# A change to a kernel

A Trainium2 kernel in Tile for eight cores. Each change is traced through the code before it is run; then its result is given, and at the end why.

## The reference

~~~python
import jax, jax.numpy as jnp
from jax import lax
import numpy as np
D_MODEL = 1024
BATCH = 1
SEQ = 1024
DEPTH = 2
N_HEADS = D_MODEL // 128
QK_NOPE_DIM = 64
QK_ROPE_DIM = 32
QK_HEAD_DIM = QK_NOPE_DIM + QK_ROPE_DIM
V_HEAD_DIM = 64
ATTN_WIDTH = N_HEADS * V_HEAD_DIM
Q_LORA_RANK = D_MODEL // 4
KV_LORA_RANK = D_MODEL // 4
ROPE_THETA = 10000.0
Q_BLOCK = 128
FOURIER_WIDTH = D_MODEL // 2
FOURIER_GROUP_DIM = 128
N_FOURIER_GROUPS = FOURIER_WIDTH // FOURIER_GROUP_DIM
N_BRANCHES = 2
NORM_EPS = 1e-6
IN_WIDTH = (Q_LORA_RANK + KV_LORA_RANK + QK_ROPE_DIM + ATTN_WIDTH
            + 2 * FOURIER_WIDTH + N_BRANCHES * D_MODEL)
kernel_name = "hybrid_mla_fourier_gated_encoder"
def _rms_norm(x, g):
    xf = x.astype(jnp.float32)
    y = xf * lax.rsqrt(jnp.mean(xf * xf, axis=-1, keepdims=True) + NORM_EPS)
    return (y * g.astype(jnp.float32)).astype(x.dtype)
def _rope_tables(seq_len, dtype):
    half = QK_ROPE_DIM // 2
    inv_freq = ROPE_THETA ** (-jnp.arange(half, dtype=jnp.float32) / half)
    pos = jnp.arange(seq_len, dtype=jnp.float32)
    ang = pos[:, None] * inv_freq[None, :]
    return jnp.cos(ang).astype(dtype), jnp.sin(ang).astype(dtype)
def _apply_rope(x, cos, sin):
    half = QK_ROPE_DIM // 2
    x1, x2 = x[..., :half], x[..., half:]
    c, s = cos[:, None, :], sin[:, None, :]
    return jnp.concatenate([x1 * c - x2 * s, x2 * c + x1 * s], axis=-1)
def _split_in(p):
    sizes = [Q_LORA_RANK, KV_LORA_RANK, QK_ROPE_DIM, ATTN_WIDTH,
             FOURIER_WIDTH, FOURIER_WIDTH, D_MODEL]
    idx = []
    acc = 0
    for s in sizes:
        acc += s
        idx.append(acc)
    return jnp.split(p, idx, axis=-1)
def _bidirectional_attention(q, k, v):
    b, h, s, dk = q.shape
    nb = s // Q_BLOCK
    scale = QK_HEAD_DIM ** -0.5
    qb = q.reshape(b, h, nb, Q_BLOCK, dk).transpose(2, 0, 1, 3, 4)
    def one_block(q_blk):
        sc = jnp.einsum('bhqd,bhkd->bhqk', q_blk, k).astype(jnp.float32) * scale
        p = jax.nn.softmax(sc, axis=-1)
        return jnp.einsum('bhqk,bhkd->bhqd', p.astype(v.dtype), v)
    o = lax.map(one_block, qb)
    return o.transpose(1, 2, 0, 3, 4).reshape(b, h, s, V_HEAD_DIM)
def _mla_branch(c_q, c_kv, k_pe, q_latent_g, kv_latent_g, w_uq, w_ukv,
                q_head_g, k_head_g, cos, sin):
    b, s, _ = c_q.shape
    q = (_rms_norm(c_q, q_latent_g) @ w_uq).reshape(b, s, N_HEADS, QK_HEAD_DIM)
    kv = (_rms_norm(c_kv, kv_latent_g) @ w_ukv).reshape(b, s, N_HEADS, QK_NOPE_DIM + V_HEAD_DIM)
    k_nope, v = kv[..., :QK_NOPE_DIM], kv[..., QK_NOPE_DIM:]
    k_pe_h = jnp.broadcast_to(k_pe[:, :, None, :], (b, s, N_HEADS, QK_ROPE_DIM))
    k = jnp.concatenate([k_nope, k_pe_h], axis=-1)
    q = _rms_norm(q, q_head_g)
    k = _rms_norm(k, k_head_g)
    q = jnp.concatenate([q[..., :QK_NOPE_DIM], _apply_rope(q[..., QK_NOPE_DIM:], cos, sin)], axis=-1)
    k = jnp.concatenate([k[..., :QK_NOPE_DIM], _apply_rope(k[..., QK_NOPE_DIM:], cos, sin)], axis=-1)
    o = _bidirectional_attention(q.transpose(0, 2, 1, 3), k.transpose(0, 2, 1, 3),
                                 v.transpose(0, 2, 1, 3))
    return o.transpose(0, 2, 1, 3).reshape(b, s, ATTN_WIDTH)
def _fourier_branch(u):
    b, s, _ = u.shape
    ug = u.astype(jnp.float32).reshape(b, s, N_FOURIER_GROUPS, FOURIER_GROUP_DIM)
    f = jnp.real(jnp.fft.fft2(ug, axes=(1, 3), norm='ortho'))
    return f.reshape(b, s, FOURIER_WIDTH).astype(u.dtype)
def setup_float32(seed: int = 0) -> dict:
    key = jax.random.key(0)
    ks = jax.random.split(key, 14)
    L, D = DEPTH, D_MODEL
    def nrm(k, shape, fan_in):
        return jax.random.normal(k, shape, jnp.float32) * fan_in ** -0.5
    def gain(k, shape):
        return 1.0 + 0.05 * jax.random.normal(k, shape, jnp.float32)
    return {
        "x": jax.random.normal(ks[0], (BATCH, SEQ, D), jnp.float32),
        "norm_g": gain(ks[1], (L, D)),
        "w_in": nrm(ks[2], (L, D, IN_WIDTH), D),
        "q_latent_g": gain(ks[3], (L, Q_LORA_RANK)),
        "kv_latent_g": gain(ks[4], (L, KV_LORA_RANK)),
        "w_uq": nrm(ks[5], (L, Q_LORA_RANK, N_HEADS * QK_HEAD_DIM), Q_LORA_RANK),
        "w_ukv": nrm(ks[6], (L, KV_LORA_RANK, N_HEADS * (QK_NOPE_DIM + V_HEAD_DIM)), KV_LORA_RANK),
        "q_head_g": gain(ks[7], (L, QK_HEAD_DIM)),
        "k_head_g": gain(ks[8], (L, QK_HEAD_DIM)),
        "w_attn_proj": nrm(ks[9], (L, ATTN_WIDTH, D), ATTN_WIDTH),
        "w_fourier_proj": nrm(ks[10], (L, FOURIER_WIDTH, D), FOURIER_WIDTH),
        "b_merge": 0.1 * jax.random.normal(ks[11], (L, N_BRANCHES, D), jnp.float32),
        "w_out": nrm(ks[12], (L, D, D), D) * (2 * DEPTH) ** -0.5,
    }
def reference_float32(x, norm_g, w_in, q_latent_g, kv_latent_g, w_uq, w_ukv, q_head_g,
              k_head_g, w_attn_proj, w_fourier_proj, b_merge, w_out):
    _, s, _ = x.shape
    cos, sin = _rope_tables(s, x.dtype)
    for l in range(DEPTH):
        h = _rms_norm(x, norm_g[l])
        p = h @ w_in[l]
        c_q, c_kv, k_pe, z_a, u_f, z_f, g_a, g_f = _split_in(p)
        o_a = _mla_branch(c_q, c_kv, k_pe, q_latent_g[l], kv_latent_g[l], w_uq[l], w_ukv[l],
                          q_head_g[l], k_head_g[l], cos, sin)
        y_a = (o_a * jax.nn.silu(z_a)) @ w_attn_proj[l]
        y_f = (_fourier_branch(u_f) * jax.nn.silu(z_f)) @ w_fourier_proj[l]
        m = (jax.nn.sigmoid(g_a + b_merge[l, 0]) * y_a
             + jax.nn.sigmoid(g_f + b_merge[l, 1]) * y_f)
        x = x + m @ w_out[l]
    return x
_drawn_inputs = setup_float32
def setup_float32(seed=0):
    import zlib
    import numpy as np
    out = dict(_drawn_inputs(seed))
    spreads = {}
    factors = {'norm_g': 4.523,
     'q_latent_g': 8.0,
     'kv_latent_g': 8.0,
     'w_uq': 3.629,
     'w_ukv': 3.277,
     'q_head_g': 8.0,
     'k_head_g': 8.0,
     'w_attn_proj': 3.274,
     'b_merge': 8.0}
    for name, (base, spread) in spreads.items():
        noise = np.random.default_rng([zlib.crc32(name.encode()), seed]).standard_normal(out[name].shape)
        drawn = base * np.exp(spread * noise) if base else spread * noise
        out[name] = __import__('jax').numpy.asarray(drawn.astype(out[name].dtype))
    for name, factor in factors.items():
        out[name] = (out[name] * factor).astype(out[name].dtype)
    return out
def setup_inputs():
    return {k: jnp.asarray(v).astype(jnp.bfloat16) for k, v in setup_float32(0).items()}
def reference(**inputs):
    out = reference_float32(**{k: v.astype(jnp.float32) for k, v in inputs.items()})
    return jax.tree.map(lambda v: v.astype(jnp.bfloat16), out)
~~~

## The kernel

This version passes the check below. Parts that the changes do not touch are left out, as marked.

~~~python
from collections import deque
import numpy as np
from concourse import mybir
import concourse.bass as bass
BF = mybir.dt.bfloat16
F32 = mybir.dt.float32
F16 = mybir.dt.float16
FR = mybir.dt.float32r
AF = mybir.ActivationFunctionType
OP = mybir.AluOpType
AX = mybir.AxisListType
GROUPS = [list(range(8))]
EPS = 1e-6
QK_SCALE = 96.0 ** -0.5
def input_shard_spec():
    return {}
def _tables():
    n = np.arange(128)
    t1 = np.zeros((128, 8, 16, 2))
    for r in range(8):
        k2 = r + 8 * np.arange(16)
        a = 2 * np.pi * np.outer(n, k2) / 128
        t1[:, r, :, 0] = np.cos(a)
        t1[:, r, :, 1] = -np.sin(a)
    t1 = t1.reshape(128, 256) / np.sqrt(128)
    a = 2 * np.pi * np.outer(n, n) / 128
    c, s = np.cos(a) / np.sqrt(128), np.sin(a) / np.sqrt(128)
    t2 = np.concatenate([c, -s, s, c], axis=1)
    tw = np.zeros((8, 128, 2, 128))
    for pid in range(8):
        for j1 in range(8):
            for q in range(16):
                k = pid + 8 * q + 128 * np.arange(8)
                th = 2 * np.pi * j1 * k / 1024
                cols = q + 16 * np.arange(8)
                tw[pid, j1 * 16 + q, 0, cols] = np.cos(th)
                tw[pid, j1 * 16 + q, 1, cols] = np.sin(th)
    tw *= 0.5 / np.sqrt(8)
    inv = 10000.0 ** (-np.arange(16) / 16.0)
    cs = np.zeros((8, 128, 64))
    for pid in range(8):
        ang = ((8 * n + pid)[:, None] * inv[None]).astype(np.float64)
        cs[pid] = np.concatenate([np.cos(ang), np.cos(ang), np.sin(ang), np.sin(ang)], axis=1)
    eye = np.eye(128)
    t16 = np.concatenate([t1, t2], axis=1).astype(np.float16)
    e32 = eye.astype(np.float32)
    return t16, tw.reshape(8, 128, 256).astype(np.float16), cs.astype(np.float32), e32
def kernel(tc, ins, outs):
    nc = tc.nc
    T16, TW, CS, E32 = _tables()
    t16_d = nc.inline_tensor(T16, name="t16_c")
    tw_d = nc.inline_tensor(TW, name="tw_c")
    cs_d = nc.inline_tensor(CS, name="cs_c")
    e32_d = nc.inline_tensor(E32, name="e32_c")
    pid = nc.sync.partition_id()
    ACT, DVE, POOL, PE = nc.scalar, nc.vector, nc.gpsimd, nc.tensor
# ... lines 57 to 63 left out
    ):
        def psW(name, shape=(128, 512), dt=F32):
            return pp.tile(list(shape), dt, name=name, tag="W", bufs=2)
        def psS(name, shape=(128, 512), dt=F32):
            return pp.tile(list(shape), dt, name=name, tag="S", bufs=2)
        def psT(name, shape=(128, 512), dt=F32):
            return pp.tile(list(shape), dt, name=name, tag="T", bufs=2)
        def psO(name, shape=(128, 512), dt=F32):
            return pp.tile(list(shape), dt, name=name, tag="O", bufs=2)
        ACT.preload_act_table_set("natural_log_exp_and_others")
        xrow = cst.tile([128, 1024], BF, name="xrow")
# ... lines 75 to 78 left out
        e32 = cst.tile([128, 128], F32, name="e32")
        ACT.dma_start(out=e32[:], in_=e32_d[:, :])
        vec = cst.tile([48, 128], BF, name="vec")
        ACT.dma_start(out=vec[0:16, :], in_=ins["norm_g"].rearrange("l (k p) -> (l k) p", p=128))
        ACT.dma_start(out=vec[16:48, :], in_=ins["b_merge"].rearrange("l b (k p) -> (l b k) p", p=128))
        vec2 = cst.tile([4, 96], BF, name="vec2")
        ACT.dma_start(out=vec2[0:2, :], in_=ins["q_head_g"][:, :])
        ACT.dma_start(out=vec2[2:4, :], in_=ins["k_head_g"][:, :])
        gh = cst.tile([128, 2, 2, 32], BF, name="gh")
        ACT.dma_start(out=gh[:, 0, :, :], in_=ins["q_head_g"][:, 64:96].unsqueeze(0).broadcast_to([128, 2, 32]))
        ACT.dma_start(out=gh[:, 1, :, :], in_=ins["k_head_g"][:, 64:96].unsqueeze(0).broadcast_to([128, 2, 32]))
        W = [{}, {}]
        def load_lat(l):
            w = W[l]["lat"] = wp.tile([128, 8, 544], BF, name="w_lat")
            src = ins["w_in"][l].rearrange("(k p) c -> p k c", p=128)
            for i in range(8):
                nc.sync.dma_start(out=w[:, i, :], in_=src[:, i, 0:544])
        def load_up(l):
            w = W[l]["ukv"] = wp.tile([128, 2, 1024], BF, name="w_ukv")
            src = ins["w_ukv"][l].rearrange("(k p) c -> p k c", p=128)
            for i in range(2):
                nc.sync.dma_start(out=w[:, i, :], in_=src[:, i, :])
            w = W[l]["uq"] = wp.tile([128, 2, 768], BF, name="w_uq")
            src = ins["w_uq"][l].rearrange("(k p) c -> p k c", p=128)
            for i in range(2):
                nc.sync.dma_start(out=w[:, i, :], in_=src[:, i, :])
# ... lines 105 to 107 left out
        def load_ring(l, nm):
            if nm in ("fp", "ap"):
                w = wgp.tile([128, 4, 1024], BF, name="w_" + nm, tag="g")
# ... lines 111 to 114 left out
            else:
                w = wgp.tile([128, 8, 512], BF, name="w_" + nm, tag="g")
# ... lines 117 to 120 left out
            W[l][nm] = w
        def refill(done=0):
            ring["free"] += done
            while ring["next"] < len(items) and ring["free"] > 0:
                if items[ring["next"]] == (1, "u"):
                    load_lat(1)
                    load_up(1)
                load_ring(*items[ring["next"]])
                ring["next"] += 1
                ring["free"] -= 1
        load_lat(0)
        gl = cst.tile([128, 2, 512], BF, name="gl")
        for l in range(2):
            ACT.dma_start(out=gl[:, l, 0:256], in_=ins["q_latent_g"][l:l + 1, :].broadcast_to([128, 256]))
            ACT.dma_start(out=gl[:, l, 256:512], in_=ins["kv_latent_g"][l:l + 1, :].broadcast_to([128, 256]))
        cs = cst.tile([128, 64], F32, name="cs")
        nc.sync.dma_start(out=cs[:], in_=cs_d[bass.ds(pid, 1)].rearrange("o r d -> (o r) d"))
        load_up(0)
        t16 = cst.tile([128, 768], F16, name="t16")
        ACT.dma_start(out=t16[:], in_=t16_d[:, :])
        tw = cst.tile([128, 256], F16, name="tw")
        nc.sync.dma_start(out=tw[:], in_=tw_d[bass.ds(pid, 1)].rearrange("o r d -> (o r) d"))
# ... lines 143 to 146 left out
        idb = cst.tile([128, 128], BF, name="idb")
        DVE.tensor_copy(idb[:], e32[:])
        idr = cst.tile([128, 128], FR, name="idr")
        DVE.tensor_copy(idr[:], e32[:])
        id2r = cst.tile([128, 128], FR, name="id2r")
        DVE.tensor_scalar_mul(id2r[:], e32[:], 2.0)
        negi = cst.tile([128, 128], BF, name="negi")
        DVE.tensor_scalar_mul(negi[:], e32[:], -1.0)
        onesb = cst.tile([128, 2], BF, name="onesb")
        DVE.memset(onesb[:], 1.0)
        ones16 = cst.tile([128, 128], F16, name="ones16")
        POOL.memset(ones16[:], 1.0)
        epst = cst.tile([128, 1], F32, name="epst")
        POOL.memset(epst[:], EPS)
        nmp = cst.tile([128, 8, 128], BF, name="nmp")
        POOL.memset(nmp[:], 0.0)
        va = cst.tile([128, 8, 128], F16, name="va")
        POOL.memset(va[:, :, 64:128], 2.0)
        recvK = cst.tile([128, 8, 128], FR, name="recvK")
        recvQ = [cst.tile([128, 8, 64], FR, name="recvQ%d" % h) for h in range(2)]
        recvO = [cst.tile([64, 8, 64], F16, name="recvO%d" % h) for h in range(2)]
        recvFV = cst.tile([128, 8, 16, 12], F16, name="recvFV")
        DVE.tensor_copy(recvK[96:97, :, :], ones16[96:97, :].unsqueeze(1).broadcast_to([1, 8, 128]))
        x_ps = psS("x_ps", (128, 8, 128), BF)
        for k in range(8):
            PE.transpose(x_ps[:, k, :], xrow[:, 128 * k:128 * k + 128], idb[:])
        vT_ps = psT("vT_ps", (128, 1024), BF)
        PE.transpose(vT_ps[:, 0:48], vec[:, :], idb[0:48, 0:48])
        vT = cst.tile([128, 48], F32, name="vT")
        DVE.tensor_copy(vT[:], vT_ps[:, 0:48])
        hb = cst.tile([128, 32], F32, name="hb")
        DVE.tensor_scalar_mul(hb[:], vT[:, 16:48], 0.5)
        xT = sb.tile([128, 8, 128], F32, name="xT", bufs=2)
        filler = deque()
        def fill(n=1):
            for _ in range(n):
                if filler:
                    filler.popleft()()
        tabs = []
        def head_tables():
            h_ps = psT("h_ps", (128, 1024), BF)
            PE.transpose(h_ps[0:96, 0:4], vec2[:, :], idb[0:4, 0:4])
            hg = cst.tile([96, 4], F32, name="hg")
            DVE.tensor_copy(hg[:], h_ps[0:96, 0:4])
            gqk = cst.tile([96, 2], F32, name="gqk")
            DVE.memset(gqk[64:96, :], 1.0)
            DVE.tensor_tensor(gqk[0:64, :], hg[0:64, 0:2], hg[0:64, 2:4], op=OP.mult)
            for l in range(2):
                tq = cst.tile([128, 64], F32, name="tq_%d" % l)
                tk = cst.tile([128, 64], F32, name="tk_%d" % l)
                for i in range(2):
                    POOL.tensor_tensor(tk[:, 32 * i:32 * i + 32], cs[:, 32 * i:32 * i + 32], gh[:, 1, l, :], op=OP.mult)
                    POOL.tensor_tensor(tq[:, 32 * i:32 * i + 32], cs[:, 32 * i:32 * i + 32], gh[:, 0, l, :], op=OP.mult)
                tabs.append((gqk, tq, tk))
        with tc.manual_schedule(engines={mybir.EngineType.PE, mybir.EngineType.Activation}):
            for l in range(2):
                w = W[l]
                gT = vT[:, 8 * l:8 * l + 8]
                hi = sb.tile([128, 8, 128], BF, name="hi")
                lo = sb.tile([128, 8, 128], BF, name="lo")
                sq = sb.tile([128, 8, 128], BF, name="sq")
                lat = psO("lat")
                kp = psO("kp")
                def lat_mm(k):
                    for part, src in enumerate((hi, lo)):
                        st, sp = part == 0 and k == 0, part == 1 and k == 7
                        PE.matmul(lat[:, :], src[:, k, :], w["lat"][:, k, 0:512], start=st, stop=sp)
                        PE.matmul(kp[:, 0:32], src[:, k, :], w["lat"][:, k, 512:544], start=st, stop=sp)
                def scale_x(k, src):
                    ACT.activation(hi[:, k, :], src, AF.Copy, scale=gT[:, k:k + 1])
                    DVE.scalar_tensor_tensor(lo[:, k, :], src, gT[:, k:k + 1], hi[:, k, :], op0=OP.mult, op1=OP.subtract)
                if l == 0:
                    for k in range(8):
                        scale_x(k, x_ps[:, k, :])
                        if k % 4 == 3:
                            DVE.tensor_copy(xT[:, k - 3:k + 1, :], x_ps[:, k - 3:k + 1, :])
                            POOL.tensor_tensor(sq[:, k - 3:k + 1, :], xT[:, k - 3:k + 1, :], xT[:, k - 3:k + 1, :], op=OP.mult)
                    for k in range(8):
                        lat_mm(k)
                    head_tables()
                else:
                    xn = sb.tile([128, 8, 128], F32, name="xT", bufs=2)
                    for k in range(8 + 2):
# ... lines 230 to 240 left out
                        if k >= 2:
                            lat_mm(k - 2)
                    xT = xn
                    ACT.preload_act_table_set("natural_log_exp_and_others")
                gqk, tq, tk = tabs[l]
                xg = sb.tile([128, 4, 128], F32, name="xg")
                for k in range(4, 8):
                    POOL.tensor_scalar_mul(xg[:, k - 4, :], xT[:, k, :], gT[:, k:k + 1])
                st = sb.tile([128, 16], F32, name="st", bufs=2)
                ms = psW("ms")
                for k in range(8):
                    PE.matmul(ms[:, 0:2], sq[:, k, :], onesb[:], start=k == 0, stop=k == 7)
                cg = sb.tile([128, 512], F32, name="cg")
                chi = sb.tile([128, 512], BF, name="chi")
                clo = sb.tile([128, 512], BF, name="clo")
                scr = sb.tile([128, 768], F32, name="scr")
                KV, QL = slice(256, 512), slice(0, 256)
# ... lines 258 to 263 left out
                cT = sb.tile([128, 8, 128], BF, name="cT")
# ... lines 265 to 269 left out
                ACT.activation(st[:, 0:1], ms[:, 0:1], AF.Ln, scale=1.0 / 1024, bias=epst[:])
                ACT.activation(st[:, 1:2], st[:, 0:1], AF.Exp, scale=-0.5)
                DVE.tensor_scalar(st[:, 2:3], ms[:, 0:1], EPS / 1024, EPS * EPS, op0=OP.mult, op1=OP.add)
                ACT.activation(scr[:, 0:256], lat[:, KV], AF.Square, accum_out=st[:, 3:4])
                ACT.activation(scr[:, 256:512], lat[:, QL], AF.Square, accum_out=st[:, 4:5])
                dg = sb.tile([128, 128], F16, name="dg")
                POOL.tensor_scalar_mul(dg[:], e32[:], st[:, 1:2])
                kpe = sb.tile([128, 32], F32, name="kpe")
# ... lines 278 to 281 left out
                sqp = sb.tile([128, 32], F32, name="sqp")
# ... lines 283 to 287 left out
                rb_ps = psO("rb_ps")
                PE.matmul(rb_ps[:, 0:128], ones16[:], dg[:], start=True, stop=True)
                rb = sb.tile([128, 128], F32, name="rb")
                ACT.copy(rb[:], rb_ps[:, 0:128])
# ... lines 292 to 298 left out
                hn = sb.tile([128, 8, 128], F16, name="hn")
                POOL.tensor_scalar(st[:, 9:10], st[:, 4:5], 1.0 / 256, st[:, 2:3], op0=OP.mult, op1=OP.add)
                POOL.tensor_scalar_mul(st[:, 9:10], st[:, 9:10], EPS)
                kA = sb.tile([128, 32], F32, name="kA")
                kB = sb.tile([128, 32], F32, name="kB")
# ... lines 304 to 307 left out
                for k in range(4):
                    DVE.scalar_tensor_tensor(hn[:, k, :], xT[:, k, :], gT[:, k:k + 1], rb[:], op0=OP.mult, op1=OP.mult)
                for k in range(4, 8):
                    POOL.tensor_tensor(hn[:, k, :], xg[:, k - 4, :], rb[:], op=OP.mult)
                ssh = sb.tile([128, 48], F32, name="ssh", bufs=2)
                sqk = sb.tile([128, 512], F32, name="sqk")
# ... lines 314 to 316 left out
                qA = sb.tile([128, 8, 32], F32, name="qA")
                qB = sb.tile([128, 8, 32], F32, name="qB")
                qh_ = [q_ps[b][:, 0:384].rearrange("p (h c) -> p h c", c=96) for b in range(2)]
                for b in range(2):
                    ACT.activation(scr[:, 384 * b:384 * b + 384], q_ps[b][:, 0:384], AF.Square)
                    if b == 0:
# ... lines 323 to 325 left out
                    if b == 0:
                        rk = ssh[:, 24:32]
                        DVE.tensor_scalar_mul(ssh[:, 40:48], rk, st[:, 6:7])
                        kn = sb.tile([128, 8, 96], FR, name="kn")
# ... lines 330 to 335 left out
                ACT.activation(ssh[:, 16:24], ssh[:, 8:16], AF.Ln, scale=1.0 / 96, bias=st[:, 9:10])
                ACT.activation(ssh[:, 32:40], ssh[:, 16:24], AF.Exp, scale=-0.5)
                rq = ssh[:, 32:40]
                sendFV = sb.tile([128, 8, 16, 12], F16, name="sendFV")
                sendK = sb.tile([128, 8, 128], FR, name="sendK")
                sendQ = sb.tile([128, 2, 8, 64], FR, name="sendQ")
                for b in range(2):
                    DVE.tensor_tensor(qA[:, 4 * b:4 * b + 4, :], qh_[b][:, :, 64:96], tq[:, 0:32].unsqueeze(1).broadcast_to([128, 4, 32]), op=OP.mult)
                    DVE.tensor_tensor(qB[:, 4 * b:4 * b + 4, :], qh_[b][:, :, 64:96], tq[:, 32:64].unsqueeze(1).broadcast_to([128, 4, 32]), op=OP.mult)
                DVE.tensor_tensor(qA[:, :, 0:16], qA[:, :, 0:16], qB[:, :, 16:32], op=OP.subtract)
                DVE.tensor_tensor(qA[:, :, 16:32], qA[:, :, 16:32], qB[:, :, 0:16], op=OP.add)
                qn = sb.tile([128, 8, 96], FR, name="qn")
                for b in range(2):
                    DVE.tensor_tensor(qn[:, 4 * b:4 * b + 4, 0:64], qh_[b][:, :, 0:64], rq[:, 4 * b:4 * b + 4].unsqueeze(2).broadcast_to([128, 4, 64]), op=OP.mult)
                    DVE.tensor_tensor(qn[:, 4 * b:4 * b + 4, 64:96], qA[:, 4 * b:4 * b + 4, :], rq[:, 4 * b:4 * b + 4].unsqueeze(2).broadcast_to([128, 4, 32]), op=OP.mult)
                ACT.activation(sendFV[:, :, :, 8:12], v_ps[:, :].rearrange("p (h c i) -> p h c i", c=16, i=4), AF.Copy, scale=st[:, 6:7])
                us = sb.tile([128, 512], F16, name="us")
# ... lines 353 to 356 left out
                ACT.copy(us[:], u_ps[:, :])
                def head_T(src, b, evac):
                    t_ps = psT("t_ps", (128, 4, 128), FR)
                    for i in range(4):
                        PE.transpose(t_ps[0:96, i, :], src[:, 4 * b + i, :], idr[:])
                    evac(t_ps[0:96, :, :].bitcast(F32))
                head_T(kn, 0, lambda p: ACT.copy(sendK[0:96, 0:4, :], p))
                head_T(kn, 1, lambda p: DVE.tensor_copy(sendK[0:96, 4:8, :], p))
                with tc.collective(replica_groups=GROUPS, shared_outs=[recvK[:]], sems=1, stream="k") as cc:
                    (rv,) = cc.sems
                    inc = cc.remote_dma_broadcast_einops(recvK[0:96], sendK[0:96], remote_sem=rv, rearrange="R p S f -> S p R f")
                    cc.wait_inc(rv, inc, acquire=[recvK[0:96]])
                def four1(b):
                    a_ps = psW("a_ps")
                    for i in range(2):
                        PE.matmul(a_ps[:, 256 * i:256 * i + 256], us[:, 128 * (2 * b + i):128 * (2 * b + i) + 128], T1, start=True, stop=True)
                    for i in range(2):
                        g_ = 2 * b + i
                        ACT.copy(sendFV[:, :, :, 2 * g_:2 * g_ + 2], a_ps[:, 256 * i:256 * i + 256].rearrange("p (r c i) -> p r c i", r=8, i=2))
# ... lines 376 to 391 left out
                zs = {nm: sb.tile([128, 4, 128], F16, name="zs_" + nm) for nm in ("zf", "za")}
                tg = [sb.tile([128, 512], F16, name="tg%d" % j) for j in range(4)]
                mf = sb.tile([128, 2, 512], F32, name="mf")
                fz = sb.tile([128, 4, 128], F16, name="fz")
                gs = sb.tile([128, 4, 256], F16, name="gs")
                cur = {}
                def z_unit(nm, c, l=l, w=w, hn=hn, zs=zs, cur=cur):
                    if c == 0:
                        cur["z"] = psW("z_ps")
                    z_ps = cur["z"]
                    for k in range(8):
                        PE.matmul(z_ps[:, 128 * c:128 * c + 128], w[nm][:, k, 128 * c:128 * c + 128], hn[:, k, :], start=k == 0, stop=k == 7)
                    if c == 3:
                        refill(1)
                        tz = sb.tile([128, 512], F16, name="tz", bufs=2)
                        ACT.activation(tz[:], z_ps[:, :], AF.Tanh, scale=0.5)
                        DVE.scalar_tensor_tensor(zs[nm][:].rearrange("p c r -> p (c r)"), tz[:], 1.0, z_ps[:, :], op0=OP.add, op1=OP.mult)
                def g_unit(j, c, l=l, w=w, hn=hn, tg=tg, cur=cur):
                    if c == 0:
                        cur["g"] = psW("gp")
                    gp = cur["g"]
                    for k in range(8):
                        PE.matmul(gp[:, 128 * c:128 * c + 128], w["g%d" % j][:, k, 128 * c:128 * c + 128], hn[:, k, :], start=k == 0, stop=k == 7)
                    bi = 16 * l + (8, 12, 0, 4)[j] + c
                    ACT.activation(tg[j][:, 128 * c:128 * c + 128], gp[:, 128 * c:128 * c + 128], AF.Tanh, scale=0.5, bias=hb[:, bi:bi + 1])
                    if c == 3:
                        refill(1)
                def f2_unit(b, gs=gs):
                    g_ps = psW("g_ps")
                    for i in range(2):
                        for ri, tab in ((0, T2re), (1, T2im)):
                            PE.matmul(g_ps[:, 256 * i:256 * i + 256], recvFV[:].rearrange("p s c i -> p (s c) i")[:, :, 2 * (2 * b + i) + ri], tab,
                                      start=ri == 0, stop=ri == 1)
                    DVE.tensor_copy(gs[:, 2 * b:2 * b + 2, :], g_ps[:, :].rearrange("p (g c) -> p g c", g=2))
                def f3_unit(gs=gs, fz=fz, zs=zs):
                    f_ps = psW("f_ps")
                    for g_ in range(4):
                        for ri in range(2):
                            PE.matmul(f_ps[:, 128 * g_:128 * g_ + 128], gs[:, g_, 128 * ri:128 * ri + 128], tw[:, 128 * ri:128 * ri + 128], start=ri == 0, stop=ri == 1)
                    DVE.tensor_tensor(fz[:].rearrange("p c r -> p (c r)"), f_ps[:, :], zs["zf"][:].rearrange("p c r -> p (c r)"), op=OP.mult)
                def y_unit(j, c2, w=w, fz=fz, tg=tg, mf=mf, cur=cur):
                    if c2 == 0:
                        cur["y"] = psW("yf_ps")
                    y_ps = cur["y"]
                    for c in (2 * c2, 2 * c2 + 1):
                        for k in range(4):
                            PE.matmul(y_ps[:, 128 * c:128 * c + 128], w["fp"][:, k, 512 * j + 128 * c:512 * j + 128 * c + 128], fz[:, k, :], start=k == 0, stop=k == 3)
                    if c2 == 1:
                        if j == 1:
                            refill(1)
                        DVE.scalar_tensor_tensor(mf[:, j, :], tg[j][:], 1.0, y_ps[:, :], op0=OP.add, op1=OP.mult)
# ... lines 443 to 460 left out
                mx = sb.tile([128, 8, 2], F32, name="mx", bufs=2)
                sendO = sb.tile([64, 2, 8, 64], F16, name="sendO")
                def pass1(t, hf):
                    s_ps = psS("s_ps")
                    q_t = recvQ[t // 4][0:96, 2 * (t % 4):2 * (t % 4) + 2, :]
                    PE.matmul(s_ps[:, :], q_t, recvK[0:96, 4 * hf:4 * hf + 4, :], start=True, stop=True)
                    DVE.reduce_max(mx[:, t, hf:hf + 1], s_ps[:, :], axis=AX.X)
                def rowmax(qd):
                    ts_ = slice(2 * qd, 2 * qd + 2)
                    DVE.tensor_reduce(nmp[:, ts_, 96:97], mx[:, ts_, :], axis=AX.X, op=OP.max)
                    m_ps = psT("m_ps")
                    for i in range(2):
                        PE.matmul(m_ps[:, 128 * i:128 * i + 128], nmp[:, 2 * qd + i, :], negi[:], start=True, stop=True)
                    c0 = 4 * (qd % 2)
                    ACT.copy(recvQ[qd // 2][96:97, c0:c0 + 4, :], m_ps[96:97, 0:256].rearrange("p (t r) -> p t r", t=4))
# ... lines 476 to 479 left out
                for qd in range(4):
# ... lines 481 to 484 left out
                    def pv(p, o_ps=o_ps, pts=pts):
                        for i in range(2):
                            kt = 2 * p + i
                            PE.matmul(o_ps[:, 0:256], va[:, kt, :], pts[p][:, 256 * i:256 * i + 256], start=kt == 0, stop=kt == 7)
                    for p in range(4):
# ... lines 490 to 492 left out
                        pt = ptp.tile([128, 512], F16, name="pt")
# ... lines 494 to 503 left out
                    rec = sb.tile([64, 256], F32, name="rec", bufs=2)
                    DVE.reciprocal(rec[:], o_ps[64:128, 0:256])
                    DVE.tensor_tensor(sendO[:, h, c0:c0 + 4, :], o_ps[0:64, 0:256].rearrange("p (t r) -> p t r", t=4), rec[:].rearrange("p (t r) -> p t r", t=4), op=OP.mult)
# ... lines 507 to 511 left out
                if l == 1:
                    xr = sb.tile([128, 8, 128], FR, name="xr", tag="sendK")
# ... lines 514 to 520 left out
                oz = sb.tile([128, 4, 128], F16, name="oz")
# ... lines 522 to 525 left out
                mT = sb.tile([128, 8, 128], F16, name="mT")
                for j in range(2):
# ... lines 528 to 533 left out
                    ma = sb.tile([128, 512], F32, name="ma", bufs=2)
# ... lines 535 to 538 left out
                if l == 1:
                    for j in range(2):
                        for k in range(8):
                            PE.matmul(f_out[j][:, :], mT[:, k, :], w["o%d" % j][:, k, :], start=False, stop=k == 7, skip_group_check=True)
                        so = sb.tile([128, 512], BF, name="so", bufs=2)
                        ACT.activation(so[:], f_out[j][:, :], AF.Copy, scale=0.5)
                        ga = wgp.tile([128, 8, 512], BF, name="ga", tag="g")
# ... lines 546 to 552 left out
~~~

## The check

Each version is built for the chip and then run in the instruction-level simulator with its race detector on. The run must end, and the outputs must be finite and agree with the reference within bounds. A version can fail by a data race, a semaphore race, a deadlock, NaN or inf, wrong values, a read of memory that it has not written, or a refusal by the build. The simulator fills memory that was never written with NaN and refuses most reads of bytes that still belong to an earlier tile. Tile gives a tile its slot at its first write; tiles of one tag take their slots in the order in which the code first writes them, while other ready work may be reordered; a deadlock over slots is found when the kernel is built.

## Change 1, to the kernel above

~~~diff
--- before.py
+++ after.py
@@ -44,13 +44,13 @@
     eye = np.eye(128)
     t16 = np.concatenate([t1, t2], axis=1).astype(np.float16)
     e32 = eye.astype(np.float32)
-    return t16, tw.reshape(8, 128, 256).astype(np.float16), cs.astype(np.float32), e32
+    ctw = np.concatenate([cs.astype(np.float32), tw.reshape(8, 128, 256).astype(np.float16).view(np.float32)], axis=2)
+    return t16, ctw, e32
 def kernel(tc, ins, outs):
     nc = tc.nc
-    T16, TW, CS, E32 = _tables()
+    T16, CTW, E32 = _tables()
     t16_d = nc.inline_tensor(T16, name="t16_c")
-    tw_d = nc.inline_tensor(TW, name="tw_c")
-    cs_d = nc.inline_tensor(CS, name="cs_c")
+    ctw_d = nc.inline_tensor(CTW, name="ctw_c")
     e32_d = nc.inline_tensor(E32, name="e32_c")
     pid = nc.sync.partition_id()
     ACT, DVE, POOL, PE = nc.scalar, nc.vector, nc.gpsimd, nc.tensor
@@ -84,9 +84,9 @@
         vec2 = cst.tile([4, 96], BF, name="vec2")
         ACT.dma_start(out=vec2[0:2, :], in_=ins["q_head_g"][:, :])
         ACT.dma_start(out=vec2[2:4, :], in_=ins["k_head_g"][:, :])
-        gh = cst.tile([128, 2, 2, 32], BF, name="gh")
-        ACT.dma_start(out=gh[:, 0, :, :], in_=ins["q_head_g"][:, 64:96].unsqueeze(0).broadcast_to([128, 2, 32]))
-        ACT.dma_start(out=gh[:, 1, :, :], in_=ins["k_head_g"][:, 64:96].unsqueeze(0).broadcast_to([128, 2, 32]))
+        vec3 = cst.tile([4, 256], BF, name="vec3")
+        ACT.dma_start(out=vec3[0:2, :], in_=ins["q_latent_g"][:, :])
+        ACT.dma_start(out=vec3[2:4, :], in_=ins["kv_latent_g"][:, :])
         W = [{}, {}]
         def load_lat(l):
             w = W[l]["lat"] = wp.tile([128, 8, 544], BF, name="w_lat")
@@ -129,17 +129,13 @@
                 ring["next"] += 1
                 ring["free"] -= 1
         load_lat(0)
-        gl = cst.tile([128, 2, 512], BF, name="gl")
-        for l in range(2):
-            ACT.dma_start(out=gl[:, l, 0:256], in_=ins["q_latent_g"][l:l + 1, :].broadcast_to([128, 256]))
-            ACT.dma_start(out=gl[:, l, 256:512], in_=ins["kv_latent_g"][l:l + 1, :].broadcast_to([128, 256]))
-        cs = cst.tile([128, 64], F32, name="cs")
-        nc.sync.dma_start(out=cs[:], in_=cs_d[bass.ds(pid, 1)].rearrange("o r d -> (o r) d"))
         load_up(0)
+        ctw = cst.tile([128, 192], F32, name="ctw")
+        nc.sync.dma_start(out=ctw[:], in_=ctw_d[bass.ds(pid, 1)].rearrange("o r d -> (o r) d"))
+        cs = ctw[:, 0:64]
+        tw = ctw[:, 64:192].bitcast(F16)
         t16 = cst.tile([128, 768], F16, name="t16")
-        ACT.dma_start(out=t16[:], in_=t16_d[:, :])
-        tw = cst.tile([128, 256], F16, name="tw")
-        nc.sync.dma_start(out=tw[:], in_=tw_d[bass.ds(pid, 1)].rearrange("o r d -> (o r) d"))
+        nc.sync.dma_start(out=t16[:], in_=t16_d[:, :])
         refill()
         T1 = t16[:, 0:256]
         T2re = t16[:, 256:512]
@@ -160,16 +156,20 @@
         POOL.memset(epst[:], EPS)
         nmp = cst.tile([128, 8, 128], BF, name="nmp")
         POOL.memset(nmp[:], 0.0)
-        va = cst.tile([128, 8, 128], F16, name="va")
-        POOL.memset(va[:, :, 64:128], 2.0)
+        va = cst.tile([128, 8, 66], F16, name="va")
+        POOL.memset(va[:, :, 64:66], 2.0)
+        idh = cst.tile([128, 128], F16, name="idh")
+        DVE.tensor_copy(idh[:], e32[:])
         recvK = cst.tile([128, 8, 128], FR, name="recvK")
         recvQ = [cst.tile([128, 8, 64], FR, name="recvQ%d" % h) for h in range(2)]
         recvO = [cst.tile([64, 8, 64], F16, name="recvO%d" % h) for h in range(2)]
         recvFV = cst.tile([128, 8, 16, 12], F16, name="recvFV")
         DVE.tensor_copy(recvK[96:97, :, :], ones16[96:97, :].unsqueeze(1).broadcast_to([1, 8, 128]))
-        x_ps = psS("x_ps", (128, 8, 128), BF)
-        for k in range(8):
-            PE.transpose(x_ps[:, k, :], xrow[:, 128 * k:128 * k + 128], idb[:])
+        warm = cst.tile([128, 512], BF, name="warm")
+        DVE.memset(warm[:], 0.0)
+        wm_ps = psO("wm_ps")
+        for i in range(10):
+            PE.matmul(wm_ps[:, :], warm[:, 0:128], warm[:], start=True, stop=True)
         vT_ps = psT("vT_ps", (128, 1024), BF)
         PE.transpose(vT_ps[:, 0:48], vec[:, :], idb[0:48, 0:48])
         vT = cst.tile([128, 48], F32, name="vT")
@@ -177,12 +177,24 @@
         hb = cst.tile([128, 32], F32, name="hb")
         DVE.tensor_scalar_mul(hb[:], vT[:, 16:48], 0.5)
         xT = sb.tile([128, 8, 128], F32, name="xT", bufs=2)
+        for h in range(2):
+            x_ps = psS("x_ps", (128, 4, 128), BF)
+            for k in range(4):
+                PE.transpose(x_ps[:, k, :], xrow[:, 512 * h + 128 * k:512 * h + 128 * k + 128], idb[:])
+            (DVE.tensor_copy if h == 0 else ACT.copy)(xT[:, 4 * h:4 * h + 4, :], x_ps[:, :, :])
         filler = deque()
         def fill(n=1):
             for _ in range(n):
                 if filler:
                     filler.popleft()()
         tabs = []
+        gl = cst.tile([128, 2, 512], BF, name="gl")
+        gh = cst.tile([128, 4, 32], BF, name="gh")
+        def latent_gain(l, eng):
+            g_ps = psW("gl_ps")
+            for i in range(2):
+                PE.matmul(g_ps[:, 256 * i:256 * i + 256], idb[0:4, 2 * i + l:2 * i + l + 1].broadcast_to([4, 128]), vec3[:, :], start=True, stop=True)
+            eng(gl[:, l, :], g_ps[:, :])
         def head_tables():
             h_ps = psT("h_ps", (128, 1024), BF)
             PE.transpose(h_ps[0:96, 0:4], vec2[:, :], idb[0:4, 0:4])
@@ -191,12 +203,16 @@
             gqk = cst.tile([96, 2], F32, name="gqk")
             DVE.memset(gqk[64:96, :], 1.0)
             DVE.tensor_tensor(gqk[0:64, :], hg[0:64, 0:2], hg[0:64, 2:4], op=OP.mult)
+            b_ps = psT("b_ps")
+            for i in range(4):
+                PE.matmul(b_ps[:, 32 * i:32 * i + 32], idb[0:4, i:i + 1].broadcast_to([4, 128]), vec2[:, 64:96], start=True, stop=True)
+            DVE.tensor_copy(gh[:], b_ps[:, 0:128].rearrange("p (a c) -> p a c", c=32))
             for l in range(2):
                 tq = cst.tile([128, 64], F32, name="tq_%d" % l)
                 tk = cst.tile([128, 64], F32, name="tk_%d" % l)
                 for i in range(2):
-                    POOL.tensor_tensor(tk[:, 32 * i:32 * i + 32], cs[:, 32 * i:32 * i + 32], gh[:, 1, l, :], op=OP.mult)
-                    POOL.tensor_tensor(tq[:, 32 * i:32 * i + 32], cs[:, 32 * i:32 * i + 32], gh[:, 0, l, :], op=OP.mult)
+                    POOL.tensor_tensor(tk[:, 32 * i:32 * i + 32], cs[:, 32 * i:32 * i + 32], gh[:, 2 + l, :], op=OP.mult)
+                    POOL.tensor_tensor(tq[:, 32 * i:32 * i + 32], cs[:, 32 * i:32 * i + 32], gh[:, l, :], op=OP.mult)
                 tabs.append((gqk, tq, tk))
         with tc.manual_schedule(engines={mybir.EngineType.PE, mybir.EngineType.Activation}):
             for l in range(2):
@@ -207,6 +223,16 @@
                 sq = sb.tile([128, 8, 128], BF, name="sq")
                 lat = psO("lat")
                 kp = psO("kp")
+                st = sb.tile([128, 16], F32, name="st", bufs=2)
+                dg = sb.tile([128, 128], F16, name="dg")
+                def row_stats():
+                    ms = psW("ms")
+                    for k in range(8):
+                        PE.matmul(ms[:, 0:2], sq[:, k, :], onesb[:], start=k == 0, stop=k == 7)
+                    ACT.activation(st[:, 0:1], ms[:, 0:1], AF.Ln, scale=1.0 / 1024, bias=epst[:])
+                    ACT.activation(st[:, 1:2], st[:, 0:1], AF.Exp, scale=-0.5)
+                    DVE.tensor_scalar(st[:, 2:3], ms[:, 0:1], EPS / 1024, EPS * EPS, op0=OP.mult, op1=OP.add)
+                    DVE.tensor_scalar_mul(dg[:], e32[:], st[:, 1:2])
                 def lat_mm(k):
                     for part, src in enumerate((hi, lo)):
                         st, sp = part == 0 and k == 0, part == 1 and k == 7
@@ -216,14 +242,18 @@
                     ACT.activation(hi[:, k, :], src, AF.Copy, scale=gT[:, k:k + 1])
                     DVE.scalar_tensor_tensor(lo[:, k, :], src, gT[:, k:k + 1], hi[:, k, :], op0=OP.mult, op1=OP.subtract)
                 if l == 0:
-                    for k in range(8):
-                        scale_x(k, x_ps[:, k, :])
-                        if k % 4 == 3:
-                            DVE.tensor_copy(xT[:, k - 3:k + 1, :], x_ps[:, k - 3:k + 1, :])
-                            POOL.tensor_tensor(sq[:, k - 3:k + 1, :], xT[:, k - 3:k + 1, :], xT[:, k - 3:k + 1, :], op=OP.mult)
-                    for k in range(8):
+                    for h in range(2):
+                        for k in range(4 * h, 4 * h + 4):
+                            scale_x(k, xT[:, k, :])
+                        POOL.tensor_tensor(sq[:, 4 * h:4 * h + 4, :], xT[:, 4 * h:4 * h + 4, :], xT[:, 4 * h:4 * h + 4, :], op=OP.mult)
+                    for k in range(4):
                         lat_mm(k)
+                    latent_gain(0, ACT.copy)
                     head_tables()
+                    for k in range(4, 7):
+                        lat_mm(k)
+                    row_stats()
+                    lat_mm(7)
                 else:
                     xn = sb.tile([128, 8, 128], F32, name="xT", bufs=2)
                     for k in range(8 + 2):
@@ -238,18 +268,18 @@
                             DVE.scalar_tensor_tensor(xn[:, k, :], x_ps2[:, 128 * c:128 * c + 128], 0.5, xT[:, k, :], op0=OP.mult, op1=OP.add)
                             scale_x(k, xn[:, k, :])
                             POOL.tensor_tensor(sq[:, k, :], xn[:, k, :], xn[:, k, :], op=OP.mult)
+                            if k == 7:
+                                ACT.preload_act_table_set("natural_log_exp_and_others")
                         if k >= 2:
+                            if k == 9:
+                                row_stats()
                             lat_mm(k - 2)
                     xT = xn
-                    ACT.preload_act_table_set("natural_log_exp_and_others")
                 gqk, tq, tk = tabs[l]
-                xg = sb.tile([128, 4, 128], F32, name="xg")
-                for k in range(4, 8):
-                    POOL.tensor_scalar_mul(xg[:, k - 4, :], xT[:, k, :], gT[:, k:k + 1])
-                st = sb.tile([128, 16], F32, name="st", bufs=2)
-                ms = psW("ms")
-                for k in range(8):
-                    PE.matmul(ms[:, 0:2], sq[:, k, :], onesb[:], start=k == 0, stop=k == 7)
+                rb_ps = psW("rb_ps")
+                PE.matmul(rb_ps[:, 0:128], ones16[:], dg[:], start=True, stop=True)
+                rb = sb.tile([128, 128], F32, name="rb")
+                ACT.copy(rb[:], rb_ps[:, 0:128])
                 cg = sb.tile([128, 512], F32, name="cg")
                 chi = sb.tile([128, 512], BF, name="chi")
                 clo = sb.tile([128, 512], BF, name="clo")
@@ -267,13 +297,8 @@
                         for i in range(2):
                             PE.transpose(c_ps[:, 4 * n_ + 2 * j + i, :], src[:, s_.start + 128 * i:s_.start + 128 * i + 128], idb[:])
                     DVE.tensor_copy(cT[:, 4 * n_:4 * n_ + 4, :], c_ps[:, 4 * n_:4 * n_ + 4, :])
-                ACT.activation(st[:, 0:1], ms[:, 0:1], AF.Ln, scale=1.0 / 1024, bias=epst[:])
-                ACT.activation(st[:, 1:2], st[:, 0:1], AF.Exp, scale=-0.5)
-                DVE.tensor_scalar(st[:, 2:3], ms[:, 0:1], EPS / 1024, EPS * EPS, op0=OP.mult, op1=OP.add)
                 ACT.activation(scr[:, 0:256], lat[:, KV], AF.Square, accum_out=st[:, 3:4])
                 ACT.activation(scr[:, 256:512], lat[:, QL], AF.Square, accum_out=st[:, 4:5])
-                dg = sb.tile([128, 128], F16, name="dg")
-                POOL.tensor_scalar_mul(dg[:], e32[:], st[:, 1:2])
                 kpe = sb.tile([128, 32], F32, name="kpe")
                 ACT.activation(kpe[:], kp[:, 0:32], AF.Copy, scale=st[:, 1:2])
                 ACT.activation(st[:, 5:6], st[:, 3:4], AF.Ln, scale=1.0 / 256, bias=st[:, 2:3])
@@ -285,10 +310,6 @@
                 k_ps = psT("k_ps")
                 for i in range(4):
                     PE.matmul(k_ps[:, :], cT[:, i, :], ukv[:, i % 2, :, 0:64], start=i == 0, stop=i == 3)
-                rb_ps = psO("rb_ps")
-                PE.matmul(rb_ps[:, 0:128], ones16[:], dg[:], start=True, stop=True)
-                rb = sb.tile([128, 128], F32, name="rb")
-                ACT.copy(rb[:], rb_ps[:, 0:128])
                 q_ps = [psS("q_ps0"), psS("q_ps1")]
                 for b in range(2):
                     for i in range(4):
@@ -305,20 +326,24 @@
                 POOL.tensor_tensor(kB[:], kpe[:], tk[:, 32:64], op=OP.mult)
                 POOL.tensor_tensor(kA[:, 0:16], kA[:, 0:16], kB[:, 16:32], op=OP.subtract)
                 POOL.tensor_tensor(kA[:, 16:32], kA[:, 16:32], kB[:, 0:16], op=OP.add)
-                for k in range(4):
+                def hn_dve(k):
                     DVE.scalar_tensor_tensor(hn[:, k, :], xT[:, k, :], gT[:, k:k + 1], rb[:], op0=OP.mult, op1=OP.mult)
-                for k in range(4, 8):
-                    POOL.tensor_tensor(hn[:, k, :], xg[:, k - 4, :], rb[:], op=OP.mult)
+                for k in range(6):
+                    hn_dve(k)
                 ssh = sb.tile([128, 48], F32, name="ssh", bufs=2)
                 sqk = sb.tile([128, 512], F32, name="sqk")
                 ACT.activation(sqk[:], k_ps[:, :], AF.Square)
                 DVE.reduce_sum(ssh[:, 0:8], sqk[:].rearrange("p (h c) -> p h c", c=64), axis=AX.X)
                 DVE.tensor_scalar(ssh[:, 0:8], ssh[:, 0:8], st[:, 7:8], st[:, 8:9], op0=OP.mult, op1=OP.add)
+                for k in range(6, 8):
+                    hn_dve(k)
                 qA = sb.tile([128, 8, 32], F32, name="qA")
                 qB = sb.tile([128, 8, 32], F32, name="qB")
+                qp = sb.tile([128, 8, 32], F32, name="qp")
                 qh_ = [q_ps[b][:, 0:384].rearrange("p (h c) -> p h c", c=96) for b in range(2)]
                 for b in range(2):
                     ACT.activation(scr[:, 384 * b:384 * b + 384], q_ps[b][:, 0:384], AF.Square)
+                    ACT.copy(qp[:, 4 * b:4 * b + 4, :], qh_[b][:, :, 64:96])
                     if b == 0:
                         ACT.activation(ssh[:, 16:24], ssh[:, 0:8], AF.Ln, scale=1.0 / 96, bias=epst[:])
                         ACT.activation(ssh[:, 24:32], ssh[:, 16:24], AF.Exp, scale=-0.5)
@@ -333,21 +358,20 @@
                         POOL.tensor_tensor(
                             kn[:, :, 64:96], kA[:].unsqueeze(1).broadcast_to([128, 8, 32]),
                             rk.unsqueeze(2).broadcast_to([128, 8, 32]), op=OP.mult)
+                POOL.tensor_tensor(qA[:], qp[:], tq[:, 0:32].unsqueeze(1).broadcast_to([128, 8, 32]), op=OP.mult)
+                POOL.tensor_tensor(qB[:], qp[:], tq[:, 32:64].unsqueeze(1).broadcast_to([128, 8, 32]), op=OP.mult)
+                POOL.tensor_tensor(qA[:, :, 0:16], qA[:, :, 0:16], qB[:, :, 16:32], op=OP.subtract)
+                POOL.tensor_tensor(qA[:, :, 16:32], qA[:, :, 16:32], qB[:, :, 0:16], op=OP.add)
                 ACT.activation(ssh[:, 16:24], ssh[:, 8:16], AF.Ln, scale=1.0 / 96, bias=st[:, 9:10])
                 ACT.activation(ssh[:, 32:40], ssh[:, 16:24], AF.Exp, scale=-0.5)
                 rq = ssh[:, 32:40]
                 sendFV = sb.tile([128, 8, 16, 12], F16, name="sendFV")
                 sendK = sb.tile([128, 8, 128], FR, name="sendK")
                 sendQ = sb.tile([128, 2, 8, 64], FR, name="sendQ")
-                for b in range(2):
-                    DVE.tensor_tensor(qA[:, 4 * b:4 * b + 4, :], qh_[b][:, :, 64:96], tq[:, 0:32].unsqueeze(1).broadcast_to([128, 4, 32]), op=OP.mult)
-                    DVE.tensor_tensor(qB[:, 4 * b:4 * b + 4, :], qh_[b][:, :, 64:96], tq[:, 32:64].unsqueeze(1).broadcast_to([128, 4, 32]), op=OP.mult)
-                DVE.tensor_tensor(qA[:, :, 0:16], qA[:, :, 0:16], qB[:, :, 16:32], op=OP.subtract)
-                DVE.tensor_tensor(qA[:, :, 16:32], qA[:, :, 16:32], qB[:, :, 0:16], op=OP.add)
                 qn = sb.tile([128, 8, 96], FR, name="qn")
                 for b in range(2):
                     DVE.tensor_tensor(qn[:, 4 * b:4 * b + 4, 0:64], qh_[b][:, :, 0:64], rq[:, 4 * b:4 * b + 4].unsqueeze(2).broadcast_to([128, 4, 64]), op=OP.mult)
-                    DVE.tensor_tensor(qn[:, 4 * b:4 * b + 4, 64:96], qA[:, 4 * b:4 * b + 4, :], rq[:, 4 * b:4 * b + 4].unsqueeze(2).broadcast_to([128, 4, 32]), op=OP.mult)
+                    POOL.tensor_tensor(qn[:, 4 * b:4 * b + 4, 64:96], qA[:, 4 * b:4 * b + 4, :], rq[:, 4 * b:4 * b + 4].unsqueeze(2).broadcast_to([128, 4, 32]), op=OP.mult)
                 ACT.activation(sendFV[:, :, :, 8:12], v_ps[:, :].rearrange("p (h c i) -> p h c i", c=16, i=4), AF.Copy, scale=st[:, 6:7])
                 us = sb.tile([128, 512], F16, name="us")
                 u_ps = psW("u_ps")
@@ -485,7 +509,10 @@
                     def pv(p, o_ps=o_ps, pts=pts):
                         for i in range(2):
                             kt = 2 * p + i
-                            PE.matmul(o_ps[:, 0:256], va[:, kt, :], pts[p][:, 256 * i:256 * i + 256], start=kt == 0, stop=kt == 7)
+                            for t in range(2):
+                                PE.matmul(
+                                    o_ps[:, 128 * t:128 * t + 66], pts[p][:, 256 * i + 128 * t:256 * i + 128 * t + 128], va[:, kt, :],
+                                    start=kt == 0 and t == 0, stop=kt == 7, skip_group_check=True)
                     for p in range(4):
                         st_ps = psT("st_ps")
                         for i in range(2):
@@ -501,14 +528,22 @@
                         if p >= 1:
                             pv(p - 1)
                     pv(3)
-                    rec = sb.tile([64, 256], F32, name="rec", bufs=2)
-                    DVE.reciprocal(rec[:], o_ps[64:128, 0:256])
-                    DVE.tensor_tensor(sendO[:, h, c0:c0 + 4, :], o_ps[0:64, 0:256].rearrange("p (t r) -> p t r", t=4), rec[:].rearrange("p (t r) -> p t r", t=4), op=OP.mult)
+                    ov = o_ps[:, 0:256].rearrange("p (t c) -> p t c", t=2)
+                    rec = sb.tile([128, 2], F32, name="rec", bufs=2)
+                    DVE.reciprocal(rec[:], ov[:, :, 64])
+                    on = sb.tile([128, 2, 64], F16, name="on", bufs=2)
+                    DVE.tensor_tensor(on[:], ov[:, :, 0:64], rec[:].unsqueeze(2).broadcast_to([128, 2, 64]), op=OP.mult)
+                    oT_ps = psO("oT_ps", (64, 256), F16)
+                    for t in range(2):
+                        PE.transpose(oT_ps[:, 128 * t:128 * t + 128], on[:, t, :], idh[:])
+                    DVE.tensor_copy(sendO[:, h, c0:c0 + 4, :], oT_ps[:, :].rearrange("p (t r) -> p t r", t=4))
                     if qd % 2 == 1:
                         with tc.collective(replica_groups=GROUPS, shared_outs=[recvO[h][:]], sems=1, stream="o%d" % h) as cc:
                             (rv,) = cc.sems
                             inc = cc.remote_dma_broadcast_einops(recvO[h][:], sendO[:, h], remote_sem=rv, rearrange="R p S f -> S p R f")
                             cc.wait_inc(rv, inc, acquire=[recvO[h][:]])
+                if l == 0:
+                    latent_gain(1, ACT.copy)
                 if l == 1:
                     xr = sb.tile([128, 8, 128], FR, name="xr", tag="sendK")
                     POOL.tensor_copy(xr[:], xT[:])
~~~

### Trace

1. Hunks in order.
 - `_tables` packs `cs` and `tw` into `ctw` (8,128,192) fp32. `vec3` [4,256] replaces the broadcast DMAs for `gl` and `gh`.
 - One `ctw` DMA replaces two, and `t16` moves to the sync queue.
 - `va` shrinks to [128,8,66]. `idh` and `warm` are new, with ten matmuls into `wm_ps` (tag O). `x_ps` becomes two half tiles (tag S), copied to `xT`.
 - `latent_gain` (tag W) and `b_ps` (tag T) are new. `row_stats` gathers `ms`, `st` and `dg` earlier, and `rb_ps` goes from tag O to W.
 - `xg` is dropped and all `hn` goes to DVE. `qp` is new; the q rope and part of `qn` go to POOL.
 - `pv` swaps its operands. `on` and `oT_ps` (tag O) are new. `latent_gain(1)` follows the qd loop.

2. Does the packed table keep its bits? `tw.reshape(8,128,256)` as fp16 is 512 bytes per row, viewed as 128 fp32. With 64 from `cs` that makes 192, matching `ctw` [128,192]. `ctw[:, 64:192].bitcast(F16)` gives 256 fp16 columns, and `f3_unit` reads `tw[:, 128*ri:128*ri+128]`, up to 256. Both the NumPy concatenation and the DMA keep one dtype, so nothing is converted. Values below 1 in fp16 never form an all-ones fp32 exponent. `cs[:, 32*i:32*i+32]` reads columns 0..63. Closed.

3. Are the gains the right rows? `vec3` rows are q l0, q l1, kv l0, kv l1. `latent_gain(l)` uses identity column `2*i+l`: for l=0, rows 0 and 2; for l=1, rows 1 and 3. They land in columns 0:256 and 256:512, where `QL` and `KV` point. The product is 1 times a bf16 value plus zeros, hence exact. The step-0 stationary is [4,128] with K=4, and both operands start at partition 0. The Trainium skill's TensorE page allows a weight column step from -1,023 to 1,024 for the fast load, and 0 lies inside. For `gh`, i=0..3 gives q0,q1,k0,k1; the readers use `2 + l` for k and `l` for q. This matches.

4. Is `gl[:, l]` written before its reader? For l=0, `latent_gain(0, ACT.copy)` precedes the later latent code. For l=1, it runs at the end of layer 0. The reading lines are left out, but any read under layer l comes after these writes in program order, and Tile tracks that dependency.

5. Does `row_stats` see the right `st`? `lat_mm` assigns its own local `st, sp`, while `row_stats` reads the enclosing `st`, which is made before either function is called in each layer. Layer 0: `sq` halves come from POOL over 0:4 and 4:8, and `ms` runs after `lat_mm(6)`, reading all eight. Layer 1: the call is at k=9, after `sq[:, 7, :]` is issued in the k=7 trip. `ms`, `lat` and `kp` are separate tiles, so `start=True` on `ms` does not clear the open groups. Closed.

6. Can W or O run out? W in layer 0: `gl_ps` is freed by an ACT copy; `ms` by ACT Ln and DVE; `rb_ps` by an ACT copy. All these readers are issued soon after their writes. O: `wm_ps` has no reader and ends with its tenth matmul; `lat` and `kp` then hold both slots, and `rb_ps` no longer queues there. PE order is lat 0-3, gains, tables, lat 4-6, ms, lat 7, rb; ACT order is scale copies, gain copy, Ln, Exp, rb copy. The rb matmul waits for DVE's `dg`, which waits for ACT's Exp, which waits for `ms`, earlier on PE. No cycle. The loop's O order is `o_ps`, `oT_ps`, next `o_ps`: the transposes wait for DVE reads of an `o_ps` already complete, and the next `o_ps` can take the released slot. The line making `o_ps` is left out; a printed `o_ps[64:128, 0:256]` read shows it covers 128 partitions.

7. Does `latent_gain(1)` collide with a half-done filler unit? Such a unit holds one W slot through `cur`. `gl_ps` takes the other and is freed by its ACT copy without needing the unit to finish. No wait goes back to the filler.

8. Does the accumulation in `pv` add correctly? p=0,i=0: t=0 has start true and writes columns 0..65 over 128 partitions. The skill's PSUM page says this clears bits over the whole 2 KiB bank for the written quadrants. t=1, start false, columns 128..193: bits are clear, so it overwrites. At kt=1 both sets of bits are set and both add; kt=3 likewise; kt=7 closes each. No second `first_mm` enters the bank in between, since in `o_ps` only kt=0, t=0 has start true. The moving operand is 66 columns, the stationary 128 by 128 fp16.

9. Are the outputs laid out as before? The out partition is the query within block t. `ov` views 256 as (2,128); index 64 is column 64 or 192, both written with twice the sum, because `va[:, :, 64:66]` is 2.0. Columns 0..63 carry values. Nothing reads the unwritten columns 66..127. The divisor remains twice the sum, as the old 2.0 block had. `on[:, t, :]` [128,64] transposes to [64,128] at column 128t, so column 128t+p is query 128t+p, and splitting 256 as (4,64) restores the old order. Input, `idh` and `oT_ps` are all fp16, with even unit-step runs on 4-byte boundaries, so transpose pairing is harmless.

10. Who writes `va[:, :, 0:64]`? That line is left out and unchanged. The old value rows of `o_ps` were 0:64, so the value columns are 0:64 and fit in 66.

11. Are the moved operands legal? POOL cannot touch PSUM: `qp` is copied by ACT from `qh_` first, and POOL reads only `qp`, `tq`, `qB`, `rq`, `qA` in SBUF. `sq` now reads `xT`. The DVE normalisation has a single PSUM tensor input. In the rope, qA[0:16] takes minus qB[16:32], then qA[16:32] takes plus qB[0:16]; neither read half was overwritten. POOL writes `qn` as float32r, as it already writes `kn`. `hn` for k=0..7 multiplies xT, gain and rb, replacing `xg` with the same factors in the same order.

12. SBUF space: `warm`, `qp`, `vec3`, `idh` and `on` add about 3.3 KiB. `xg`, most of `va` and the old `rec` remove about 5 KiB. No growth.

13. Does the moved table preload matter? It follows `scale_x(7)` at k=7; no ACT work comes between it and the Ln, and the Ln and Exp of `row_stats` come after it on the in-order queue. Closed.

14. Weighing: no fault was found. The riskiest new access is the t=1 accumulation with no start of its own, closed by `start=kt == 0 and t == 0` clearing the bank beforehand. The remaining doubts are the builder's view of a step-0 stationary operand and the unseen lines. The forecast is that the version passes.

Verdict before the run: it passes the check (chance of passing: 85 in 100).

### Result

The version passed the check.

## Why change 1 passed

A near version produced NaN or inf:

~~~text
concourse.bass_interp.WorkerFailure: Worker process crashed during simulation: 1 (exit code 1), 2 (exit code 1), 3 (exit code 1), 4 (exit code 1), 5 (exit code 1), 6 (exit code 1), 7 (exit code 1), 8 (exit code 1)
Worker 1 raised bass_rust.NonfiniteError: ctw_c has 322 nan elements, 0.6551106770833333%
(The other workers' errors are in this exception's `raised`, and on stderr.)
~~~

From that version to this one:

~~~diff
--- before.py
+++ after.py
@@ -45,5 +45,5 @@
     t16 = np.concatenate([t1, t2], axis=1).astype(np.float16)
     e32 = eye.astype(np.float32)
-    ctw = np.concatenate([cs.astype(np.float32).view(np.float16).reshape(8, 128, 128), tw.reshape(8, 128, 256).astype(np.float16)], axis=2)
+    ctw = np.concatenate([cs.astype(np.float32), tw.reshape(8, 128, 256).astype(np.float16).view(np.float32)], axis=2)
     return t16, ctw, e32
 def kernel(tc, ins, outs):
@@ -131,8 +131,8 @@
         load_lat(0)
         load_up(0)
-        ctw = cst.tile([128, 384], F16, name="ctw")
+        ctw = cst.tile([128, 192], F32, name="ctw")
         nc.sync.dma_start(out=ctw[:], in_=ctw_d[bass.ds(pid, 1)].rearrange("o r d -> (o r) d"))
-        cs = ctw[:, 0:128].bitcast(F32)
-        tw = ctw[:, 128:384]
+        cs = ctw[:, 0:64]
+        tw = ctw[:, 64:192].bitcast(F16)
         t16 = cst.tile([128, 768], F16, name="t16")
         nc.sync.dma_start(out=t16[:], in_=t16_d[:, :])
~~~

The place most likely to break is the table that carries two dtypes in one tensor. The message says `ctw_c has 322 nan elements`: the simulator scans what a core reads of the inline tensor, in the dtype of the view through which it is read, for non-finite values. The DMA reads `ctw_d` with no bitcast, so in the near version that dtype was the declared fp16, through `cs.astype(np.float32).view(np.float16)`. The low half of an fp32 cosine or sine is arbitrary mantissa bits, and some of those halves have all five fp16 exponent bits set, which reads as NaN when any mantissa bit is set. The printed 0.655% of 322 elements means 49152 elements, which is one core's 128 by 384 table.

This version declares fp32 and views the fp16 twiddles as pairs: `tw.reshape(8, 128, 256).astype(np.float16).view(np.float32)`. The fp32 exponent then comes from the upper fp16 value's exponent and top mantissa bits. An all-ones fp32 exponent needs that fp16 exponent to be all ones, and the table is scaled by `0.5 / np.sqrt(8)`, so each magnitude is at most about 0.177. No pair can be NaN or inf. The readers recover the bits with `cs = ctw[:, 0:64]` and `tw = ctw[:, 64:192].bitcast(F16)`. That the failing read went through an fp16 view is read off the message's element count, which fits 384 fp16 columns and not 192 fp32 ones.

On a chip. No chip run of this version is shown, and a pass in the simulator leaves that open.

The trace in hindsight. Step 2 decided it: "Values below 1 in fp16 never form an all-ones fp32 exponent" is exactly what separates the two versions. Its shapes recount: 64 plus 128 is 192, and 256 fp16 columns. Step 12's additions of about 3.3 KiB hold: per partition `warm` and `qp` take 1024 bytes each, `vec3` 512, `idh` 256 and `on` 2 times 256, which is 3328 bytes. Removals of about 5 KiB hold: `xg` 2048, `va` 992, `rec` about 2032. Its words "most of `va`" are false, since 992 of 2048 bytes is less than half. Step 1 is false where it says that `vec3` replaces the broadcast DMAs for `gh`: `vec3` feeds only `gl`, and `gh` is now built from `vec2[:, 64:96]` through `b_ps`. Step 11's "`sq` now reads `xT`" names no change, since `sq` read `xT` before as well; it is `scale_x` in layer 0 that moved from `x_ps` to `xT`. The result settles the doubt in step 14 about the step-0 stationary operand, for the build and simulator only. Steps 4, 6 and 10 leaned partly on left-out lines.

To carry over. When a change packs constants of two dtypes into one inline tensor, check which values the dtype of each view that reads it, for a DMA without a bitcast the declared one, makes of the other's bits: fp32 data viewed as fp16 can read as NaN, while small fp16 values viewed in pairs as fp32 stay finite.
